# A change to a kernel

A Trainium2 kernel in raw Bass. Each change is traced through the code before it is run; then its result is given, and at the end why.

## The inputs

From the reference program:

~~~python
D_MODEL = 2048
BATCH = 1
SEQ = 256
DEPTH = 1
DEC_BATCH = 8
DEC_SEQ = 1
PAST_LEN = 2048
PAGE_SIZE = 128
A_HEADS = 12
A_HD = 64
A_W = A_HEADS * A_HD
BRANCHES = ((128, 1), (512, 4), (2048, 16))
MAX_WIN = max(w for w, _ in BRANCHES)
A_SCALE = A_HD ** -0.5
NUM_BUCKETS = 32
MAX_DISTANCE = MAX_WIN
POOL_WINDOWS = (2, 4, 8, 16)
POOL_G = len(POOL_WINDOWS)
POOL_W = D_MODEL - A_W
POOL_C = POOL_W // POOL_G
POOL_HIST = max(POOL_WINDOWS) - 1
IN_W = 3 * A_W + POOL_W
N_MEM = 256
X_HEADS = 4
X_HD = 128
X_W = X_HEADS * X_HD
X_SCALE = X_HD ** -0.5
N_GROUPS = 4
E_PER_GROUP = 8
N_EXPERTS = N_GROUPS * E_PER_GROUP
TOP_K = 2
D_EXPERT = 512
MOE_BLOCK = 128
EPS = 1e-6
kernel_name = "hymba_dilated_pool_hmoe_step"
~~~

The reference program's inputs, by name, type and shape:

~~~text
x_prompt: float32 [1, 256, 2048]
x_sample: float32 [8, 1, 2048]
cache_win_k: float32 [1, 8, 2048, 12, 64]
cache_win_v: float32 [1, 8, 2048, 12, 64]
state_pool: float32 [1, 8, 15, 1280]
cache_mem_k: float32 [1, 8, 256, 4, 128]
cache_mem_v: float32 [1, 8, 256, 4, 128]
mem_prompt: float32 [1, 256, 2048]
rel_bias: float32 [32, 12]
norm_mix_g: float32 [1, 2048]
w_in: float32 [1, 2048, 3584]
q_norm_g: float32 [1, 64]
k_norm_g: float32 [1, 64]
pool_w: float32 [1, 4, 320, 320]
pool_scale: float32 [1, 1280]
w_out: float32 [1, 2048, 2048]
norm_cross_g: float32 [1, 2048]
norm_mem_g: float32 [1, 2048]
w_cq: float32 [1, 2048, 512]
w_ck: float32 [1, 2048, 512]
w_cv: float32 [1, 2048, 512]
cq_norm_g: float32 [1, 128]
ck_norm_g: float32 [1, 128]
w_co: float32 [1, 512, 2048]
norm_ffn_g: float32 [1, 2048]
w_rg: float32 [1, 2048, 4]
b_rg: float32 [1, 4]
w_re: float32 [1, 2048, 32]
b_re: float32 [1, 32]
w_e_gate: float32 [1, 32, 2048, 512]
w_e_up: float32 [1, 32, 2048, 512]
w_e_down: float32 [1, 32, 512, 2048]
~~~

## The kernel

This version passes the check below. Parts that the changes do not touch are left out, as marked.

~~~python
from contextlib import ExitStack
import math
import numpy as np
import concourse.bass as bass
from concourse import mybir
F32 = mybir.dt.float32
I32 = mybir.dt.int32
U32 = mybir.dt.uint32
ALU = mybir.AluOpType
ACT = mybir.ActivationFunctionType
AX = mybir.AxisListType
P = 128
D = 2048
KT = D // P
SEQ = 256
PT = SEQ // P
NB = 8
TOK = SEQ + NB
H, HD = 12, 64
# ... lines 20 to 26 left out
WB = 2048
# ... lines 28 to 31 left out
NE = NG * EG
# ... lines 33 to 35 left out
BLK = 32
# ... lines 37 to 61 left out
VG = 3
# ... lines 63 to 118 left out
def hybrid_decoder_layer(nc, a):
    with ExitStack() as ctx:
        def sem(name):
            return ctx.enter_context(nc.semaphore(name))
# ... lines 123 to 127 left out
        xT = sb("xT", [P, KT, TOK])
        hreg = sb("hreg", [P, KT * TOK])
        Z = sb("Z", [P, 12576])
        qkm = sb("qkm", [P, 4096])
        ident = sb("ident", [P, P])
        tri = sb("tri", [P, P])
        ones = sb("ones", [P, P])
# ... lines 135 to 141 left out
        gE = sb("gE", [P, KT])
# ... lines 143 to 153 left out
        slot2 = ring[:, 2, :]
# ... lines 155 to 198 left out
        CQ, CO = WOUT + 4, WOUT + 5
# ... lines 200 to 222 left out
        s_flat = s_in[:].rearrange("p a b c -> p (a b c)")
        q_flat = psm[:, 1, 0:XH * NB * NB].rearrange("p (h x) -> p h x", h=XH)
        p_flat = s_flat[:, 0:2 * XH * NB * NB].rearrange("p (t h x) -> p t h x", t=2, h=XH)
# ... lines 226 to 228 left out
        x3 = Z[:, 0:3 * D].rearrange("p (t n) -> p t n", t=3)
        x3s = Z[:, 2 * D:2 * D + 512]
        xn = Z[:, 3 * D:6 * D].rearrange("p (t n) -> p t n", t=3)
        LT = wr[:].rearrange("p k n -> p (k n)")[0:36, 0:TOK]
# ... lines 233 to 239 stand in the diff
        eq = rt[:, 512:704].rearrange("p (s t j) -> p s t j", s=2, t=3)
        eqg = rt[:, 704:896].rearrange("p (s t j) -> p s t j", s=2, t=3)
# ... lines 242 to 247 stand in the diff
        VB, AB = pb[0:4], pb[4:8]
        ident_landed, memg_landed = sem("ident_landed"), sem("memg_landed")
        first_landed, const_landed = sem("first_landed"), sem("const_landed")
# ... lines 251 to 274 left out
        xv_landed = sem("xv_landed")
        wq_scaled = sem("wq_scaled")
        acc_done = sem("acc_done")
# ... lines 278 to 284 stand in the diff
        router_landed = sem("router_landed")
# ... lines 286 to 300 stand in the diff
        quarter_landed = sem("quarter_landed")
        LAST_LANDED = [16, 16, 16, 16 * (NE - 1)]
        cdr = a["const"]
# ... lines 304 to 309 left out
            assert i != CK
            eng.wait_ge(w_landed[i % 2], 16 * (i // 2 + i % 2))
        def v_at(name, j=0):
# ... lines 313 to 318 stand in the diff
            if i in (CK, CV):
                eng.wait_ge(v_filled, v_at(("ck", "cv")[i]))
            elif i < IN0 + 4:
                eng.wait_ge(v_filled, v_at("in", i - IN0))
# ... lines 323 to 326 left out
            elif i < CQ:
                eng.wait_ge(v_filled, v_at("out", 4 * (i - WOUT) + 3))
            elif i == CQ:
                eng.wait_ge(v_filled, v_at("cq", 3))
# ... lines 331 to 338 left out
        def _(sp):
            def big(i):
# ... lines 341 to 343 left out
                if IN0 <= i < POOLW:
                    n = i - IN0
                    src = a["w_in"][0][:, 512 * n:512 * n + 512].rearrange("(k p) n -> p k n", p=P)
                elif i == POOLW:
                    dst, src = pw, a["pool_w"][0].rearrange("g c d -> (g c) d").rearrange("(k p) d -> p k d", p=P)
                elif WOUT <= i < CQ:
                    n = i - WOUT
                    src = a["w_out"][0][:, 512 * n:512 * n + 512].rearrange("(k p) n -> p k n", p=P)
                else:
                    src = a[{CV: "w_cv", CQ: "w_cq", CO: "w_co"}[i]][0]
                    src = src.rearrange("(p k) n -> p k n", k=KT) if i == CV else src.rearrange("(k p) n -> p k n", p=P)
                    if i == CO:
                        dst = ring[:, i % 2, :].rearrange("p (k n) -> p k n", k=XH)
                sp.dma_start(dst, src).then_inc(w_landed[i % 2], 16)
# ... lines 358 to 368 left out
            sp.dma_start(b36[:, NG:36], a["b_re"].to_broadcast([P, NE])).then_inc(router_landed, 16)
            big(IN0)
            sp.wait_ge(v_freed, v_at("bias", 0))
            sp.dma_start(bias_dram[:, :], brow[0:H, :]).then_inc(brow_stored, 16)
            sp.wait_ge(brow_stored, 16)
            sp.wait_ge(v_freed, v_at("bias", 1))
# ... lines 375 to 392 left out
            sp.wait_ge(v_freed, v_at("in", 4))
            for dst, src in ((a["win_v_prompt"][0, 0].rearrange("(t p) h e -> p t (h e)", p=P), z[:, 0:2, 2 * AW:3 * AW]),
                             (a["win_v_sample"][0, :, WB - 1].rearrange("b h e -> b (h e)"), z[0:NB, 2, 2 * AW:3 * AW])):
                sp.dma_start(dst, src).then_inc(rows_stored, 16)
# ... lines 397 to 399 left out
            sp.wait_ge(v_filled, v_at("score", 11))
# ... lines 401 to 409 left out
            def gate_up(i, e, half):
                for m in range(2):
                    w = a[("w_e_gate", "w_e_up")[m]][0]
                    src = w[e] if isinstance(i, int) else w[bass.ds(e, 1)].rearrange("o k n -> (o k) n")
                    sp.dma_start(ring[:, half, 4096 * m:4096 * m + 4096].rearrange("p (k n) -> p k n", k=8),
                                 src.rearrange("(p k) n -> p k n", k=KT)[:, 8 * half:8 * half + 8, :])\
                        .then_inc(gu_landed[half], 16)
            def gate_up_quarter(e, half, q, landed):
                k, at = 8 * half + 4 * q, 2048 * q
                for m in range(2):
                    src = a[("w_e_gate", "w_e_up")[m]][0][e].rearrange("(p k) n -> p k n", k=KT)
                    sp.dma_start(ring[:, half, 4096 * m + at:4096 * m + at + 2048].rearrange("p (k n) -> p k n", k=4),
# ... lines 422 to 428 stand in the diff
                    sp.wait_ge(gu_used[half], i)
# ... lines 430 to 436 stand in the diff
            down(0, 0)
            sp.wait_ge(a_filled, a_at("xval", 3))
            sp.dma_start(down1[0], w1[:, 0:2]).then_inc(dn1_landed, 16)
            piece_used(sp, CO)
            gate_up(0, 0, 1)
            sp.dma_start(down1[1], w1[:, 2:4]).then_inc(dn1_landed, 16)
            for half in range(2):
                for q in range(2):
                    sp.wait_ge(*((gu_used[half], 1) if q else (first_quarter, half + 1)))
                    gate_up_quarter(1, half, q, gu_landed[half] if q else second_landed[half])
            with sp.Fori(2, NE - 1) as i:
                expert_weights(i, i)
            sp.wait_ge(gu_used[0], NE - 1)
            gate_up(NE - 1, NE - 1, 0)
            sp.wait_ge(gu_used[1], NE - 1)
# ... lines 452 to 458 stand in the diff
            sp.wait_ge(slots_ready, 1)
            n_over = sp.value_load(ov_i[0:1, OVB:OVB + 1], min_val=0, max_val=OVB)
            with sp.If(n_over > 0):
                with sp.Fori(NE, NBLK) as i:
                    expert_weights(i, sp.value_load(ov_i[0:1, bass.ds(i - NE, 1)], min_val=0, max_val=NE - 1))
            for n, t, hf in ((1, 0, 0), (2, 1, 0), (3, 0, 1), (5, 1, 1)):
                c = slice(1024 * hf, 1024 * hf + 1024)
                sp.wait_ge(x_final, n)
                sp.dma_start(a["y_prompt"][0, t * P:(t + 1) * P, c], x3[:, t, c]).then_inc(stored, 16)
# ... lines 468 to 475 left out
        def _(pool):
# ... lines 477 to 482 left out
            def key_rows(b):
# ... lines 484 to 487 left out
                pool.dma_start(qrep[:, b % 2], qs_dram[b:b + 1, :].to_broadcast([P, AW])).then_inc(key_landed[b % 2], 16)
# ... lines 489 to 495 left out
            for dst, src in ((rb[0:NBUCKET], a["rel_bias"]), (ohp[0:33], cc("ohp", 33)), (ohs[0:33], cc("ohs", 33)),
                             (tri[:], cc("tri")), (flip, cc("flip")), (moec[:], cc("moe")), (corr[:], cc("corr")),
                             (poolsc[:].rearrange("p g b -> p (g b)"), cc("pools")), (sel[:], cc("sel"))):
                pool.dma_start(dst, src).then_inc(const_landed, 16)
# ... lines 500 to 502 left out
            for i, g in enumerate(("q_norm_g", "k_norm_g")):
                pool.dma_start(gqk[:, i, :], a[g].to_broadcast([P, HD])).then_inc(const_landed, 16)
            pool.dma_start(gck[:, 0, :], a["ck_norm_g"].to_broadcast([P, XD])).then_inc(const_landed, 16)
            pool.dma_start(b36[:, 0:NG], a["b_rg"].to_broadcast([P, NG])).then_inc(const_landed, 16)
            pool.dma_start(gE[:], a["norm_ffn_g"][0].rearrange("(p k) -> p k", k=KT)).then_inc(const_landed, 16)
# ... lines 508 to 518 left out
            pool.wait_ge(v_filled, v_at("score", 11))
# ... lines 520 to 523 left out
            pool.wait_ge(v_freed, v_at("svals"))
# ... lines 525 to 535 left out
            pool.wait_ge(v_filled, v_at("out", KT - 1))
            memory_rows(1, 7, xv[7], xv_landed)
        @block.tensor
        def _(pe):
            nv = na = 0
            mm = nc.tensor.matmul
            turn = nc.tensor.transpose
# ... lines 543 to 579 left out
            turn(vbank("gains")[:, 0:NGAIN], grow, ident[0:NGAIN, 0:NGAIN]).then_inc(v_filled, 1)
            def memory_keys(tile, bk, filled):
                for k in range(KT):
                    if k % 4 == 0:
                        pe.wait_ge(ck_landed[k // 4], 16)
                    if k % 2 == 0:
                        pe.wait_ge(v_freed, v_at("mem", k // 2))
# ... lines 587 to 592 left out
            for k in range(KT):
# ... lines 594 to 596 left out
                turn(bk[:, SEQ:TOK], xraw[0:NB, 2, P * k:P * k + P], ident[0:NB, 0:NB]).then_inc(a_filled, 1)
# ... lines 598 to 600 left out
            mm(bk[0:H, 0:384], rb[0:33], ohp[0:33, :], start=True, stop=True).then_inc(v_filled, 1)
# ... lines 602 to 675 left out
            def value(p):
                pe.wait_ge(a_freed, a_at("turn", 2 * p + 1))
# ... lines 678 to 771 left out
            pe.wait_ge(v_freed, v_at("svals"))
# ... lines 773 to 796 left out
            def cross_query(h, bk=None, ks=range(KT)):
                bk = bk or vbank("cq")
                for k in ks:
                    if h == 0 and k == KT - 1:
                        pe.wait_ge(v_freed, v_at("out", KT - 1))
# ... lines 802 to 804 left out
            def query_sum(h):
# ... lines 806 to 809 left out
                mm(bk[:, 0:TOK], ones[:], sqq[h % 2], start=False, stop=True).then_inc(a_filled, 1)
# ... lines 811 to 875 left out
            turn(abank("xsturned")[:, 0:P], osb, ident[:]).then_inc(a_filled, 1)
# ... lines 877 to 879 left out
            wo = ring[:, CO % 2, :].rearrange("p (k n) -> p k n", k=XH)
            def route(k):
                pe.wait_ge(co_added, k + 1)
# ... lines 883 to 898 stand in the diff
                for h in range(XH):
                    last = mm(pb[o % 4][:, 0:TOK], wo[:, h, P * o:P * o + P], oT[:, h, :], start=(h == 0), stop=(h == XH - 1))
# ... lines 901 to 909 stand in the diff
            for t in range(3):
                n = P if t < 2 else NB
                last = mm(bk[0:n, t:t + 1], SUMS[1][0][:, P * t:P * t + n], ones[:, 0:1], start=True, stop=True)
            last.then_inc(v_filled, 1)
            pe.wait_ge(logits_copied, 1)
            bk = vbank("logits")
            for t in range(3):
# ... lines 917 to 951 stand in the diff
                    n = P if t < 2 else NB
                    last = nc.tensor.transpose(pb[2][:, P * t:P * t + n], gw[0:n, t].rearrange("p c j -> p (c j)"), ident[0:n, 0:n])
                last.then_inc(gt_filled, 1)
            def combine(blocks, t, banks=pb[4:8]):
                for c in range(4):
                    r = slice(32 * c, 32 * c + 32)
                    out, cols = (banks[c][:, :], slice(P * t, P * t + P)) if t < 2 else (banks[0][32 * c:32 * c + NB, :], slice(SEQ, TOK))
                    last = mm(out, GT[r, cols], yo[r, :], start=True, stop=True)
                last.then_inc(y_filled, 1)
            def combine_in_turn(blocks, t):
                if t == 0:
                    pe.wait_ge(yo_ready, blocks)
                    pe.wait_ge(gt_ready, blocks)
                if t < 2:
                    pe.wait_ge(y_added, 3 * (blocks - 1) + t)
# ... lines 967 to 982 left out
            def expert(i, last_of_all=False):
                first = isinstance(i, int) and i == 0
                pe.wait_ge(xt_ready, i + 1)
                if not first:
                    pe.wait_ge(hid_ready, i)
                second = isinstance(i, int) and i == 1
                for half in range(2):
                    in_two = second or last_of_all and half == 1
                    whole = (gu_landed[half], 32 * (i + 1))
                    pe.wait_ge(*((second_landed[half], 32) if second else (quarter_landed, 32) if in_two else whole))
                    w = ring[:, half, :].rearrange("p (m k n) -> p m k n", m=2, k=8)
                    for k8 in range(8):
                        if in_two and k8 == 4:
# ... lines 996 to 1025 stand in the diff
                    w = [down1[f // 2][:, f % 2] for f in range(4)]
                else:
                    pe.wait_ge(dn_landed, 16 * i)
                for f in range(4):
                    for c in range(4):
                        last = mm(pb[3][32 * c:32 * c + 32, :], aT[:, 32 * f:32 * f + 32], w[f][:, 512 * c:512 * c + 512],
# ... lines 1032 to 1042 stand in the diff
            n_over = pe.value_load(ov_i[0:1, OVB:OVB + 1], min_val=0, max_val=OVB)
            with pe.If(n_over > 0):
                pe.wait_ge(quarter_landed, 32)
# ... lines 1046 to 1050 left out
                pe.wait_ge(gt_ready, NBLK)
                pe.wait_ge(y_added, 3 * (NBLK - 1))
                pe.wait_ge(xt_ready, NBLK + 1)
                results(0)
                results(1)
            with pe.Else():
# ... lines 1057 to 1061 left out
                pe.wait_ge(gt_ready, NE)
                pe.wait_ge(last_landed[2], LAST_LANDED[2])
                last_down(1, (0, 1), pb[2])
                pe.wait_ge(y_added, 3 * (NE - 1))
# ... lines 1066 to 1072 left out
        def _(act):
            na = nroot = nsq = 0
            copy = nc.scalar.copy
# ... lines 1076 to 1084 left out
            def cache_part(n=1):
                nonlocal parts
                for _ in range(n):
                    b, kv, q = parts // 8, parts // 4 % 2, parts % 4
                    parts += 1
                    src = a[("cache_win_k", "cache_win_v")[kv]][0, b, 1:WB].rearrange("s h e -> s (h e)")
                    dst = a[("win_k_sample", "win_v_sample")[kv]][0, b, 0:WB - 1].rearrange("s h e -> s (h e)")
                    if q == 3:
                        act.dma_start(dst[2032:WB - 1], src[2032:WB - 1]).then_inc(copied, 16)
# ... lines 1094 to 1096 left out
            def square(out, src, **kw):
                nonlocal nsq
                nsq += 1
                nc.scalar.activation(out, src, ACT.Square, **kw).then_inc(squared, 1)
            def roots(src, dst):
# ... lines 1102 to 1104 left out
                nc.scalar.activation(dst, src, ACT.Sqrt).then_inc(root_ready, 1)
# ... lines 1106 to 1108 left out
            act.dma_start(ident[:], cc("ident")).then_inc(ident_landed, 16)
# ... lines 1110 to 1133 left out
            act.wait_ge(v_freed, v_at("ck"))
# ... lines 1135 to 1143 left out
            for n in range(5):
                width = 512 if n < 4 else 256
                if n == 3:
                    act.wait_ge(a_freed, na)
                    act.wait_ge(v_freed, v_at("in", 2))
# ... lines 1149 to 1222 left out
            for hf in range(2):
                bk = filled("sturn")
                for t, n in enumerate(DEC_ROWS):
                    src = bk[0:n, P * t:P * t + P].rearrange("p (i x) -> p i x", i=4)[:, :, 0:H].rearrange("p i (g s) -> p i g s", g=VG)
# ... lines 1227 to 1245 left out
            def query_square(h):
                act.wait_ge(v_filled, v_at("cq", h))
# ... lines 1248 to 1291 left out
            for t in range(2):
                last = copy(p_flat[:, t, :, 0:NB * NB:NB + 1], bk[:, t, :, 0:NB])
            freed(last)
            cross_turned(3)
            cross_value(2)
            cache_part()
            freed(copy(osb, filled("xsvals")[:, 0:XD]))
# ... lines 1299 to 1348 stand in the diff
            with act.If(n_over > 0):
                with act.Fori(NE - 1, NBLK) as i:
                    expert(i)
            with act.Else():
                expert(NE - 1, last_of_all=True)
                act.wait_ge(dn_used, NE)
                nc.scalar.copy(yo[0:64, :], pb[3][0:64, :]).then_inc(yo_ready, 1)
                act.wait_ge(dn_used, NE + 1)
                nc.scalar.copy(yo[64:P, :], pb[2][64:P, :]).then_inc(yo_ready, 1)
            act.wait_ge(x_final, 4)
            for c in range(4):
                act.dma_start(a["y_sample"][:, 0, 512 * c:512 * c + 512], x3s[32 * c:32 * c + NB, :]).then_inc(stored, 16)
        @block.vector
        def _(dve):
# ... lines 1363 to 1471 left out
            def enter(p):
                if p >= 2:
                    dve.wait_ge(a_filled, a_at("turn", 2 * (p - 2) + 1))
# ... lines 1475 to 1493 left out
            def pool_sums(tiles, levels, only_last=None):
                j0, n = tiles[0], len(tiles)
                link(TT(S0[:, 0:n, 1:UC], uT[:, j0:j0 + n, 1:UC], uT[:, j0:j0 + n, 0:UC - 1], ALU.add))
                for lv in range(1, levels):
                    src, dst = (S0, S1) if lv % 2 else (S1, S0)
# ... lines 1499 to 1563 left out
            TT(wr[:], wr[:], gT[:, 3 * KT:4 * KT].unsqueeze(2).to_broadcast([P, KT, 36]), ALU.mult).then_inc(wr_scaled, 1)
# ... lines 1565 to 1571 left out
            for o in range(KT):
                freed(TT(xT[:, o, :], filled("out")[:, 0:TOK], xT[:, o, :], ALU.add))
                if o == 2:
                    dve.wait_ge(a_filled, a_at("sel"))
                    V.memset(q_flat, 0.0)
                    V.memset(s_flat, 0.0).then_inc(own_zero, 1)
                if o:
                    add_squares(o - 1, SQ_OUT, 0)
                if o in (KT - 3, KT - 2):
                    piece_landed(dve, CQ)
                    for k in range(8 * (o - KT + 3), 8 * (o - KT + 3) + 8, 4):
                        w = wk(CQ)[:, k:k + 4, :]
                        TT(w, w, gT[:, 2 * KT + k:2 * KT + k + 4].unsqueeze(2).to_broadcast([P, 4, 512]), ALU.mult).then_inc(wq_scaled, 1)
            add_squares(KT - 1, SQ_OUT, 0)
            def query_norm(h):
                dve.wait_ge(v_filled, v_at("cq", h))
# ... lines 1588 to 1593 left out
            def cross_least(h):
                dve.wait_ge(v_filled, v_at("xscore", h))
# ... lines 1596 to 1630 left out
            V.tensor_copy(q_flat[:, :, 0:NB * NB:NB + 1], xqT[:, :, SEQ:TOK]).then_inc(qown_ready, 1)
# ... lines 1632 to 1636 left out
            assert nv == v_at("xscore", 3)
            dve.wait_ge(v_filled, v_at("xsscore"))
            V.tensor_reduce(st[:, 112:113], VB[(v_at("xsscore") - 1) % 4][:, 0:NM], AX.X, ALU.min).then_inc(s_biased, 1)
# ... lines 1640 to 1644 left out
            for o in range(KT):
                dve.wait_ge(co_filled, o + 1)
                TT(xT[:, o, :], pb[o % 4][:, 0:TOK], xT[:, o, :], ALU.add).then_inc(co_added, 1)
# ... lines 1648 to 1655 stand in the diff
            dve.wait_ge(v_freed, nv)
            dve.nop().then_inc(mean_ready, 1)
            rooted()
# ... lines 1659 to 1673 stand in the diff
                return x.to_broadcast([P, 3, n])
            bk = filled("logits")
            for t in range(3):
                n = P if t < 2 else NB
                last = V.scalar_tensor_tensor(out=L36[0:n, t, :], in0=bk[0:n, 36 * t:36 * t + 36], scalar=st[0:n, 9 + t:10 + t],
# ... lines 1679 to 1681 left out
            lg = L36[:, :, 0:NG]
            link(V.tensor_reduce(gmax, lg, AX.X, ALU.max))
            link(TT(ohg, lg, b(gmax, NG), ALU.is_equal))
            link(TT(ohg, ohg, moec[:, NE - NG:NE].unsqueeze(1).to_broadcast([P, 3, NG]), ALU.mult))
            link(V.tensor_reduce(cm, ohg, AX.X, ALU.max))
            link(TT(ohg, ohg, b(cm, NG), ALU.is_equal))
            link(V.tensor_scalar(pen, ohg, -NEG, NEG, ALU.mult, ALU.add))
            for t in range(3):
# ... lines 1690 to 1696 stand in the diff
            for t in range(3):
                last = V.max_index(top_i[:, t, :], best[:, t, :], le[:, t, :])
            link(last)
            link(TT(chosen, top_i[:, :, 0:2], no_token, ALU.add))
# ... lines 1701 to 1707 stand in the diff
            link(TT(before[:, 2 * NE:3 * NE], before[:, NE:2 * NE], pairs[:, 1, :], ALU.add))
            TT(before[:, 3 * NE:4 * NE], before[:, 2 * NE:3 * NE], pairs[:, 2, :], ALU.add).then_inc(pairs_ready, 1)
            TT(lg2, lg, b(gmax, NG), ALU.subtract).then_inc(exp_in, 1)
            TT(e2, m2, m1, ALU.subtract).then_inc(exp_in, 1)
            link(TT(first_of, pairs[:, :, 0:1], st[:, 9:12].unsqueeze(2), ALU.mult))
            FAR = 65536.0
            pos = filled("pos")
            p3 = pos[:, 0:96].rearrange("p (t n) -> p t n", t=3)
            TT(pick, counting, b(p3[:, :, 0:1], BLK), ALU.is_equal).then_inc(picked, 1)
            dve.wait_ge(picked, 1)
            TT(pick, pick, b(first_of, BLK), ALU.mult).then_inc(pick_ready, 1)
# ... lines 1719 to 1727 left out
            def weights_of_pairs():
                dve.wait_ge(exp_out, 1)
                link(V.tensor_reduce(gsum, lg2, AX.X, ALU.add))
                dve.wait_ge(exp_out, 2)
                link(V.reciprocal(pgrp, gsum))
                link(V.tensor_scalar(both, e2, 1.0, None, ALU.add))
                link(V.reciprocal(share, both))
                link(TT(gates[:, 0, :].unsqueeze(2), share, pgrp, ALU.mult))
                link(TT(gates[:, 1, :].unsqueeze(2), gates[:, 0, :].unsqueeze(2), e2, ALU.mult))
            def blocks_over():
                link(V.tensor_scalar(xo, cnt, float(BLK), None, ALU.is_gt))
                for j in range(2, -(-TOK // BLK)):
                    link(V.scalar_tensor_tensor(out=xo, in0=cnt, scalar=float(BLK * j), in1=xo, op0=ALU.is_gt, op1=ALU.add))
                link(TT(c2[0:NE, 0, :], xo[0:NE, :], ident[0:NE, 0:NE], ALU.mult))
                link(V.tensor_reduce(cm2[0:NE, 0, :], c2[0:NE, 0, :], AX.X, ALU.add))
# ... lines 1743 to 1749 stand in the diff
                link(TT(cmp, cmp, moec[:, NE:2 * NE], ALU.subtract))
                link(TT(full, full, cmp.unsqueeze(1).to_broadcast([P, 3, NE]), ALU.mult))
                for s, oh in enumerate((oh1, oh2)):
                    link(TT(c2, oh, full, ALU.mult))
                    link(V.tensor_reduce(cm2, c2, AX.X, ALU.add))
                    link(TT(slots[:, s, :], slots[:, s, :], cm2[:, :, 0], ALU.add))
                o3 = rt[0:1, 0:OVB * NE].rearrange("p (o e) -> p o e", o=OVB)
                link(TT(o3, moec[0:1, 2 * NE + 3:2 * NE + 3 + OVB].unsqueeze(2).to_broadcast([1, OVB, NE]),
                        xinc[0:1, :].unsqueeze(1).to_broadcast([1, OVB, NE]), ALU.is_ge))
                link(V.tensor_reduce(rt[0:1, 1400:1400 + OVB], o3, AX.X, ALU.add))
# ... lines 1760 to 1764 left out
            def choose(i):
                if not (isinstance(i, int) and i == 0):
                    dve.wait_ge(slots_moved, i)
                    dve.wait_ge(gw_ready, i)
                    dve.wait_ge(xe_filled, i)
# ... lines 1770 to 1772 left out
                if not (isinstance(i, int) and i == 0):
                    V.tensor_tensor(pick, eq[:, 0], eq[:, 1], ALU.add).then_inc(picked, 1)
                    dve.wait_ge(picked, i + 1)
                    V.tensor_tensor(pick, pick, st[:, 9:12].unsqueeze(2).to_broadcast([P, 3, BLK]), ALU.mult).then_inc(pick_ready, 1)
                V.tensor_scalar(slots[:], slots[:], -float(BLK), None, ALU.add).then_inc(slots_moved, 1)
            def weigh(i):
                V.tensor_tensor(eqg, eq, gates[:].unsqueeze(3).to_broadcast([P, 2, 3, BLK]), ALU.mult).then_inc(eqg_ready, 1)
                dve.wait_ge(eqg_ready, i + 1)
# ... lines 1781 to 1789 stand in the diff
                if t == 2:
                    last = V.tensor_tensor(x3s, banks[0][:, :], x3s, ALU.add)
                for c in range(4 if t < 2 else 0):
                    d = x3[:, t, 512 * c:512 * c + 512]
                    last = V.tensor_tensor(d, banks[c][:, :], d, ALU.add)
                last.then_inc(y_added, 1)
# ... lines 1796 to 1804 left out
            def expert(i, last_of_all=False):
                first = isinstance(i, int) and i == 0
# ... lines 1807 to 1810 left out
                if not last_of_all:
# ... lines 1812 to 1814 left out
                dve.wait_ge(hid_seq, 3 * i + 1)
                V.reciprocal(gr, gd).then_inc(hid_seq, 1)
                dve.wait_ge(hid_seq, 3 * i + 2)
# ... lines 1818 to 1832 stand in the diff
                expert(i)
            n_over = dve.value_load(ov_i[0:1, OVB:OVB + 1], min_val=0, max_val=OVB)
            with dve.If(n_over > 0):
                with dve.Fori(NE - 1, NBLK) as i:
                    expert(i)
            with dve.Else():
                expert(NE - 1, last_of_all=True)
# ... lines 1840 to 1863 left out
~~~

## The check

Each version is built for the chip and then run in the instruction-level simulator with its race detector on. The run must end, and the outputs must be finite and agree with the reference within bounds. A version can fail by a data race, a semaphore race, a deadlock, NaN or inf, wrong values, a read of memory that it has not written, or a refusal by the build. The simulator fills memory that was never written with NaN and refuses most reads of bytes that still belong to an earlier tile.

## Change 1, to the kernel above

~~~diff
--- before.py
+++ after.py
@@ -233,7 +233,7 @@
         xfree = xT[:].rearrange("p k t -> p (k t)")
         rt = xfree[:, 0:1600]
         xe = xfree[:, 1600:2112]
-        XT = xfree[:, 2112:2624].rearrange("p (j s) -> p j s", j=4)
+        XT = xfree[:, 2112:2624].rearrange("p (k s) -> p k s", k=KT)
         ge, gd, gr, hid, aT = (xfree[:, 2624 + 128 * i:2752 + 128 * i] for i in range(5))
         GT = xfree[:, 3264:3264 + TOK]
         yo = rt[:, 0:512]
@@ -242,6 +242,8 @@
         gw = rt[:, 896:1280].rearrange("p (t c j) -> p t c j", t=3, c=4)
         pick = rt[:, 1280:1376].rearrange("p (t j) -> p t j", t=3)
         rt2 = xfree[:, 3528:4224]
+        pairs, before = s_flat[:, 408:504], s_flat[:, 504:632]
+        group_exp, second_exp = s_flat[:, 686:698], s_flat[:, 698:701]
         over_cols = rt2[0:NE, 480:480 + NE]
         down1 = [r.rearrange("p (k n) -> p k n", k=2) for r in (qkm[:, :], hreg[:, 0:4096])]
         pb = [ctx.enter_context(nc.psum_tensor(f"pb{i}", [P, 512], F32)) for i in range(8)]
@@ -278,7 +280,7 @@
         q_ready, own_zero, qown_ready = sem("q_ready"), sem("own_zero"), sem("qown_ready")
         mem_stored = sem("mem_stored")
         co_filled, co_added = sem("co_filled"), sem("co_added")
-        back_filled, back_copied = sem("back_filled"), sem("back_copied")
+        back_filled, back_copied, sample_filled = sem("back_filled"), sem("back_copied"), sem("sample_filled")
         logits_filled, logits_copied = sem("logits_filled"), sem("logits_copied")
         xn_ready, over_done = sem("xn_ready"), sem("over_done")
         wr_scaled = sem("wr_scaled")
@@ -286,15 +288,15 @@
         exp_in, exp_out = sem("exp_in"), sem("exp_out")
         pairs_ready, over_cols_ready, over_filled = sem("pairs_ready"), sem("over_cols_ready"), sem("over_filled")
         slots_ready = sem("slots_ready")
-        pick_ready, xe_filled, xe_ready = sem("pick_ready"), sem("xe_filled"), sem("xe_ready")
+        pick_ready, xe_filled, xe_turned = sem("pick_ready"), sem("xe_filled"), sem("xe_turned")
         eq_ready, picked, slots_moved, eqg_ready = sem("eq_ready"), sem("picked"), sem("slots_moved"), sem("eqg_ready")
         gw_ready, gt_filled, gt_ready = sem("gw_ready"), sem("gt_filled"), sem("gt_ready")
         gu_landed, gu_used = [sem("gu_landed0"), sem("gu_landed1")], [sem("gu_used0"), sem("gu_used1")]
         first_quarter, second_landed = sem("first_quarter"), [sem("second_landed0"), sem("second_landed1")]
         dn_landed, dn1_landed, dn_used = sem("dn_landed"), sem("dn1_landed"), sem("dn_used")
-        xt_filled, xt_ready = sem("xt_filled"), sem("xt_ready")
+        xt_ready = sem("xt_ready")
         gate_exp, hid_seq, hid_ready = sem("gate_exp"), sem("hid_seq"), sem("hid_ready")
-        hidT_filled, hidT_ready = sem("hidT_filled"), sem("hidT_ready")
+        hidT_ready = sem("hidT_ready")
         yo_ready, y_filled, y_added = sem("yo_ready"), sem("y_filled"), sem("y_added")
         x_final, out_filled = sem("x_final"), sem("out_filled")
         last_landed = [sem(f"last_landed{i}") for i in range(3)] + [dn_landed]
@@ -313,6 +315,7 @@
             return nth(V_ORDER, name, j)
         def a_at(name, j=0):
             return nth(A_ORDER, name, j)
+        ROWS = [pb[5], pb[6], pb[v_at("pos") % 4], pb[4]]
         N_FIRST, N_CONST = 6, 18
         SQ_OUT, SQ_CQ, SQ_CO = 10, 10 + KT, 14 + KT
         def piece_used(eng, i):
@@ -422,7 +425,7 @@
                                  src[:, k:k + 4, :]).then_inc(landed, 16)
             def down(i, e):
                 src = a["w_e_down"][0][e] if isinstance(i, int) else a["w_e_down"][0][bass.ds(e, 1)].rearrange("o k n -> (o k) n")
-                sp.dma_start(slot2.rearrange("p (k n) -> p k n", k=4), src.rearrange("(k p) n -> p k n", p=P))\
+                sp.dma_start(slot2, src.rearrange("(p k) n -> p (k n)", k=4))\
                     .then_inc(dn_landed, 16)
             def expert_weights(i, e):
                 for half in range(2):
@@ -430,7 +433,7 @@
                     gate_up(i, e, half)
                 sp.wait_ge(dn_used, i)
                 down(i, e)
-            w1 = a["w_e_down"][0][1].rearrange("(k p) n -> p k n", p=P)
+            w1 = a["w_e_down"][0][1].rearrange("(p k) n -> p k n", k=4)
             piece_used(sp, CQ)
             gate_up(0, 0, 0)
             sp.wait_ge(v_filled, v_at("xsscore"))
@@ -452,7 +455,7 @@
             for q in range(2):
                 gate_up_quarter(NE - 1, 1, q, gu_landed[1] if q else quarter_landed)
             sp.wait_ge(dn_used, NE - 1)
-            w = a["w_e_down"][0][NE - 1].rearrange("(k p) n -> p k n", p=P)
+            w = a["w_e_down"][0][NE - 1].rearrange("(p k) n -> p k n", k=4)
             for q in range(4):
                 c, f = slice(1024 * (q // 2), 1024 * (q // 2) + 1024), slice(2 * (q % 2), 2 * (q % 2) + 2)
                 sp.dma_start(slot2.rearrange("p (k n) -> p k n", k=4)[:, f, c], w[:, f, c]).then_inc(last_landed[q], 16)
@@ -883,16 +886,17 @@
                 last = mm(pb[4][0:36, 0:TOK], wr[:, k, :], xT[:, k, :], start=(k == 0), stop=(k == KT - 1))
                 if k == KT - 1:
                     last.then_inc(logits_filled, 1)
-            def rows_back(j):
-                for t in range(3):
-                    n = P if t < 2 else NB
-                    if j:
-                        pe.wait_ge(back_copied, 3 * j - 2 + t)
-                    for i in range(4):
-                        last = turn(pb[5 + t][0:n, P * i:P * i + P], xT[:, 4 * j + i, P * t:P * t + n], ident[:])
-                    for i in range(4 if t == 2 and j else 0):
-                        last = mm(pb[7][32 * j:32 * j + NB, P * i:P * i + P], xT[:, 4 * j + i, SEQ:TOK], ident[:], start=True, stop=True)
-                    last.then_inc(back_filled, 1)
+            def rows_back(u):
+                j, t = u // 2, u % 2
+                if u >= 4:
+                    pe.wait_ge(xn_ready, u - 3)
+                for i in range(4):
+                    last = mm(ROWS[u % 4][:, P * i:P * i + P], xT[:, 4 * j + i, P * t:P * t + P], ident[:], start=True, stop=True)
+                last.then_inc(back_filled, 1)
+            def sample_rows_back(j):
+                for i in range(4):
+                    last = mm(pb[7][32 * j:32 * j + NB, P * i:P * i + P], xT[:, 4 * j + i, SEQ:TOK], ident[:], start=True, stop=True)
+                last.then_inc(sample_filled, 1)
             for o in range(KT):
                 if o >= 4:
                     pe.wait_ge(co_added, o - 3)
@@ -901,9 +905,8 @@
                 last.then_inc(co_filled, 1)
                 if o >= 2:
                     route(o - 2)
-                if o >= 5 and o % 4 == 1:
-                    rows_back((o - 5) // 4)
             route(KT - 2)
+            rows_back(0)
             route(KT - 1)
             pe.wait_ge(acc_done, 2 * KT - 2)
             bk = vbank("ssum")
@@ -917,35 +920,34 @@
                 n = P if t < 2 else NB
                 last = turn(bk[0:n, 36 * t:36 * t + 36], LT[:, P * t:P * t + n], ident[0:36, 0:36])
             last.then_inc(v_filled, 1)
-            rows_back(3)
+            rows_back(1)
+            sample_rows_back(0)
+            for j in range(1, 4):
+                rows_back(2 * j)
+                rows_back(2 * j + 1)
+                sample_rows_back(j)
             def keep_busy(n):
                 for _ in range(n):
                     mm(pb[4][:, 0:P], ident[:], ident[:], start=True, stop=True)
-            keep_busy(14)
             pe.wait_ge(pairs_ready, 1)
             bk = vbank("pos")
-            pairs, before = rt[:, 0:96], rt[:, 96:224]
             mm(bk[:, 0:128], ones[:], before, start=True, stop=False)
             mm(bk[:, 0:96], tri[:], pairs, start=False, stop=True).then_inc(v_filled, 1)
             keep_busy(9)
             all_emptied()
             pe.wait_ge(xn_ready, 12)
-            pe.wait_ge(back_copied, 12)
             def gather(i):
                 pe.wait_ge(pick_ready, i + 1)
                 if not (isinstance(i, int) and i == 0):
-                    pe.wait_ge(xt_ready, i)
+                    pe.wait_ge(xe_turned, i)
                 for t in range(3):
                     n = P if t < 2 else NB
+                    if t == 1 and not (isinstance(i, int) and i < 2):
+                        pe.wait_ge(y_added, 3 * i - 4)
                     for c in range(4):
                         last = mm(pb[0][32 * c:32 * c + 32, :], pick[0:n, t, :], xn[0:n, t, 512 * c:512 * c + 512],
                                   start=(t == 0), stop=(t == 2))
                 last.then_inc(xe_filled, 1)
-            def turn_rows(i):
-                pe.wait_ge(xe_ready, i + 1)
-                for j in range(4):
-                    last = nc.tensor.transpose(pb[0][:, P * j:P * j + P], xe[:, P * j:P * j + P], ident[:])
-                last.then_inc(xt_filled, 1)
             def turn_gates(i):
                 pe.wait_ge(gw_ready, i + 1)
                 for t in range(3):
@@ -996,30 +998,31 @@
                             pe.wait_ge(*whole)
                         k = 8 * half + k8
                         for c in range(4):
-                            last = mm(pb[1][32 * c:32 * c + 32, 0:256], XT[:, k % 4, 32 * (k // 4):32 * (k // 4) + 32],
+                            last = mm(pb[1][32 * c:32 * c + 32, 0:256], XT[:, k, :],
                                       w[:, :, k8, P * c:P * c + P], start=(k == 0), stop=(k == KT - 1))
                         if first and k8 == 3:
                             last.then_inc(first_quarter, 1)
                     last.then_inc(gu_used[half], 1)
+                    if first and half == 0:
+                        pe.wait_ge(over_cols_ready, 1)
+                        mm(pb[3][:, 0:NE], ones[0:NE, :], over_cols, start=True, stop=True).then_inc(over_filled, 1)
                     if not first:
                         combine_in_turn(i, half)
                 if last_of_all:
                     combine(i, 2, pb[0:1])
-                pe.wait_ge(hid_ready, i + 1)
-                nc.tensor.transpose(pb[2][:, 0:P], hid, ident[:]).then_inc(hidT_filled, 1)
                 if not last_of_all:
                     gather(i + 1)
                     if not first:
-                        pe.wait_ge(y_added, 3 * i - 1)
-                    turn_rows(i + 1)
-                    if not first:
                         combine_in_turn(i, 2)
+                if not first:
+                    pe.wait_ge(gt_ready, i)
+                turn_gates(i)
                 pe.wait_ge(hidT_ready, i + 1)
-                turn_gates(i)
                 if last_of_all:
                     return
                 w = [slot2[:, D * f:D * f + D] for f in range(4)]
                 if first:
+                    pe.wait_ge(over_done, 1)
                     pe.wait_ge(dn_landed, 16)
                 elif isinstance(i, int) and i == 1:
                     pe.wait_ge(dn1_landed, 2 * 16)
@@ -1032,11 +1035,8 @@
                                   start=(f == 0), stop=(f == 3))
                 last.then_inc(dn_used, 1)
             gather(0)
-            turn_rows(0)
-            pe.wait_ge(over_cols_ready, 1)
-            mm(pb[1][:, 0:NE], ones[0:NE, :], over_cols, start=True, stop=True).then_inc(over_filled, 1)
-            pe.wait_ge(over_done, 1)
             expert(0)
+            pe.wait_ge(back_copied, 3)
             expert(1)
             with pe.Fori(2, NE - 1) as i:
                 expert(i)
@@ -1299,50 +1299,47 @@
             cross_value(3)
             freed(copy(oT[:, :, SEQ:TOK], filled("xsturned")[:, 0:P].rearrange("p (h c) -> p h c", h=XH)[:, :, 0:NB]))
             assert na == len(A_ORDER)
-            def rows_back(j):
-                for t in range(3):
-                    n = P if t < 2 else NB
-                    act.wait_ge(back_filled, 3 * j + t + 1)
-                    copy(xn[0:n, t, :].rearrange("p (k m) -> p k m", k=KT)[:, :, 32 * j:32 * j + 32],
-                         pb[5 + t][0:n, :].rearrange("p (m k) -> p k m", k=KT)).then_inc(xn_ready, 1)
-                    if t < 2:
-                        copy(x3[:, t, 512 * j:512 * j + 512], pb[5 + t][:, :]).then_inc(back_copied, 1)
-                    else:
-                        copy(x3s[32 * j:32 * j + NB, :], pb[5 + t][32 * j:32 * j + NB, :]).then_inc(back_copied, 1)
+            def rows_back(u):
+                act.wait_ge(back_filled, u + 1)
+                copy(xn[:, u % 2, 512 * (u // 2):512 * (u // 2) + 512], ROWS[u % 4][:, :]).then_inc(xn_ready, 1)
+            def sample_rows_back(j):
+                act.wait_ge(sample_filled, j + 1)
+                copy(xn[0:NB, 2, 512 * j:512 * j + 512], pb[7][32 * j:32 * j + NB, :]).then_inc(xn_ready, 1)
+            def rows_kept():
+                for j in range(4):
+                    last = copy(x3s[32 * j:32 * j + NB, :], pb[7][32 * j:32 * j + NB, :])
+                last.then_inc(back_copied, 1)
+                act.wait_ge(xn_ready, 12)
+                for t in range(2):
+                    copy(x3[:, t, :], xn[:, t, :]).then_inc(back_copied, 1)
             nc.scalar.activation(st[:, 26:27], st[:, 25:26], ACT.Sqrt)
             for o in range(KT):
                 tile_square(o, co_added, o + 1, KT - 1)
                 if o in (0, 3, 6, 9, 12):
                     cache_part()
-                if o >= 5 and o % 4 == 1:
-                    rows_back((o - 5) // 4)
             act.wait_ge(logits_filled, 1)
             copy(LT, pb[4][0:36, 0:TOK]).then_inc(logits_copied, 1)
             roots(st[:, 3:6], st[:, 6:9])
-            rows_back(3)
+            for u in range(8):
+                rows_back(u)
+            for j in range(4):
+                sample_rows_back(j)
             assert parts == 8 * NB, parts
             act.wait_ge(exp_in, 1)
-            nc.scalar.activation(rt[:, 1380:1392], rt[:, 1380:1392], ACT.Exp).then_inc(exp_out, 1)
+            nc.scalar.activation(group_exp, group_exp, ACT.Exp).then_inc(exp_out, 1)
             act.wait_ge(exp_in, 2)
-            nc.scalar.activation(rt[:, 1392:1395], rt[:, 1392:1395], ACT.Exp).then_inc(exp_out, 1)
-            def rows_out(i):
-                act.wait_ge(xe_filled, i + 1)
-                nc.scalar.copy(xe, pb[0][:, :]).then_inc(xe_ready, 1)
+            nc.scalar.activation(second_exp, second_exp, ACT.Exp).then_inc(exp_out, 1)
+            rows_kept()
             def block_out(i):
                 act.wait_ge(dn_used, i + 1)
                 nc.scalar.copy(yo, pb[3][:, :]).then_inc(yo_ready, 1)
             def expert(i, last_of_all=False):
                 act.wait_ge(gu_used[1], i + 1)
                 nc.scalar.activation(ge, pb[1][:, 0:P], ACT.Exp, scale=-1.0).then_inc(gate_exp, 1)
-                act.wait_ge(hidT_filled, i + 1)
-                nc.scalar.copy(aT, pb[2][:, 0:P]).then_inc(hidT_ready, 1)
-                if not last_of_all:
-                    rows_out(i + 1)
                 act.wait_ge(gt_filled, i + 1)
                 nc.scalar.copy(GT, pb[2][:, 0:TOK]).then_inc(gt_ready, 1)
                 if not last_of_all:
                     block_out(i)
-            rows_out(0)
             with act.Fori(0, NE - 1) as i:
                 expert(i)
             n_over = act.value_load(ov_i[0:1, OVB:OVB + 1], min_val=0, max_val=OVB)
@@ -1648,8 +1645,7 @@
                 if o:
                     add_squares(o - 1, SQ_CO, KT - 1)
             add_squares(KT - 1, SQ_CO, KT - 1)
-            dve.wait_ge(back_filled, 6)
-            V.memset(rt[:, 260:368], 0.0)
+            V.memset(s_flat[:, 0:108], 0.0)
             bk = filled("ssum")
             V.tensor_scalar(st[:, 3:5], bk[:, 0:2], 1.0 / D, EPS, ALU.mult, ALU.add)
             freed(V.tensor_scalar(st[0:NB, 5:6], bk[0:NB, 2:3], 1.0 / D, EPS, ALU.mult, ALU.add))
@@ -1659,15 +1655,17 @@
             link(V.reciprocal(st[:, 9:12], st[:, 6:9]))
             def R(lo, n, r=rt):
                 return r[:, lo:lo + 3 * n].rearrange("p (t n) -> p t n", t=3)
-            L36 = R(260, 36)
-            pen, le, same, c1 = R(370, 4), R(384, NE), R(480, NE), R(576, NE)
-            lg2, e2, ohg, both, share, cm = R(1380, 4), R(1392, 1), R(864, 4), R(880, 1), R(884, 1), R(888, 1)
-            gmax, gsum, pgrp = R(892, 1), R(896, 1), R(900, 1)
-            oh1, oh2, full, c2 = R(0, NE, rt2), R(96, NE, rt2), R(192, NE, rt2), R(288, NE, rt2)
+            L36, pen, le = R(0, 36, s_flat), R(108, 4, s_flat), R(120, NE, s_flat)
+            same, c1 = R(480, NE), R(576, NE)
+            oh1, oh2, ohg = R(216, NE, s_flat), R(312, NE, s_flat), R(632, 4, s_flat)
+            gmax, gsum, pgrp = R(644, 1, s_flat), R(647, 1, s_flat), R(650, 1, s_flat)
+            lg2, e2 = R(686, 4, s_flat), R(698, 1, s_flat)
+            both, share, cm = R(701, 1, s_flat), R(704, 1, s_flat), R(707, 1, s_flat)
+            full, c2 = R(192, NE, rt2), R(288, NE, rt2)
             cnt, xo, xinc, cmp = rt2[:, 384:416], rt2[:, 416:448], rt2[:, 448:480], rt2[:, 512:544]
             cm2 = R(544, 1, rt2)
             counting = moec[:, 2 * NE + 3 + OVB:].unsqueeze(1).to_broadcast([P, 3, NE])
-            best, chosen, first_of = R(910, 8), R(936, 2), R(904, 1)
+            best, chosen, first_of = R(653, 8, s_flat), R(677, 2, s_flat), R(683, 1, s_flat)
             base = moec[:, NE:2 * NE].unsqueeze(1).to_broadcast([P, 3, NE])
             no_token = moec[:, 2 * NE:2 * NE + 3].unsqueeze(2).to_broadcast([P, 3, 2])
             def b(x, n):
@@ -1690,7 +1688,6 @@
                 last = TT(le[:, t, :].rearrange("p (g e) -> p g e", g=NG), L36[:, t, NG:36].rearrange("p (g e) -> p g e", g=NG),
                           pen[:, t, :].unsqueeze(2).to_broadcast([P, NG, EG]), ALU.add)
             link(last)
-            dve.wait_ge(back_filled, 12)
             for t in range(3):
                 last = V.max(best[:, t, :], le[:, t, :])
             link(last)
@@ -1701,7 +1698,7 @@
             TT(oh1, counting, b(chosen[:, :, 0:1], NE), ALU.is_equal)
             link(TT(oh2, counting, b(chosen[:, :, 1:2], NE), ALU.is_equal))
             m1, m2 = best[:, :, 0:1], best[:, :, 1:2]
-            pairs, before = R(0, NE), rt[:, 96:224]
+            pairs = R(408, NE, s_flat)
             link(TT(pairs, oh1, oh2, ALU.add))
             V.memset(before[:, 0:NE], 0.0)
             link(V.tensor_copy(before[:, NE:2 * NE], pairs[:, 0, :]))
@@ -1743,7 +1740,7 @@
                 V.tensor_scalar(over_cols, tri[0:NE, 0:NE], cm2[0:NE, 0, :], None, ALU.mult).then_inc(over_cols_ready, 1)
             def slots_over():
                 dve.wait_ge(over_filled, 1)
-                xb = pb[1]
+                xb = pb[3]
                 link(V.tensor_scalar(cmp, xb[:, 0:NE], float(BLK), float(NE * BLK - BLK) - FAR, ALU.mult, ALU.add))
                 link(TT(xinc, xb[:, 0:NE], xo, ALU.add))
                 dve.nop().then_inc(over_done, 1)
@@ -1781,9 +1778,11 @@
                 V.tensor_tensor(gw, eqg[:, 0].unsqueeze(2).to_broadcast([P, 3, 4, BLK]),
                                 eqg[:, 1].unsqueeze(2).to_broadcast([P, 3, 4, BLK]), ALU.add).then_inc(gw_ready, 1)
             def rows_in(i):
-                dve.wait_ge(xt_filled, i + 1)
-                V.tensor_tensor(XT.rearrange("p j (c s) -> p j c s", c=4), pb[0][:, :].rearrange("p (j c s) -> p j c s", j=4, c=4),
-                                gE[:].rearrange("p (c j) -> p j c", j=4).unsqueeze(3).to_broadcast([P, 4, 4, 32]),
+                dve.wait_ge(xe_filled, i + 1)
+                V.transpose(xe.rearrange("p (k s) -> p k s", k=KT), pb[0][:, :].rearrange("p (q k) -> p k q", k=KT))\
+                    .then_inc(xe_turned, 1)
+                dve.wait_ge(xe_turned, i + 1)
+                V.tensor_tensor(XT, xe.rearrange("p (k s) -> p k s", k=KT), gE[:].unsqueeze(2).to_broadcast([P, KT, BLK]),
                                 ALU.mult).then_inc(xt_ready, 1)
             def add_results(blocks, t, banks=pb[4:8]):
                 dve.wait_ge(y_filled, 3 * (blocks - 1) + t + 1)
@@ -1818,15 +1817,17 @@
                 V.tensor_tensor(gd, pb[1][:, 0:P], gr, ALU.mult).then_inc(hid_seq, 1)
                 dve.wait_ge(hid_seq, 3 * i + 3)
                 V.tensor_tensor(hid, pb[1][:, P:2 * P], gd, ALU.mult).then_inc(hid_ready, 1)
+                dve.wait_ge(hid_ready, i + 1)
+                V.transpose(aT.rearrange("p (f s) -> p f s", f=4), hid.rearrange("p (q f) -> p f q", f=4)).then_inc(hidT_ready, 1)
                 if not first:
                     add_results(i, 1)
                     add_results(i, 2, pb[0:1] if last_of_all else pb[4:8])
                 if not last_of_all:
                     rows_in(i + 1)
             choose(0)
+            rows_in(0)
             weights_of_pairs()
             blocks_over()
-            rows_in(0)
             slots_over()
             expert(0)
             with dve.Fori(1, NE - 1) as i:
~~~

### Trace

1. The hunks in order.
 - XT is re-viewed as (k s); its bytes stay xfree 2112:2624.
 - `pairs`, `before`, `group_exp` and `second_exp` move to s_flat.
 - Semaphores: `sample_filled` and `xe_turned` are added; `xt_filled`, `hidT_filled` and `xe_ready` go.
 - `ROWS` = pb[5], pb[6], pb[v_at("pos") % 4], pb[4].
 - The down weights load as (p k).
 - PE: `rows_back(u)` runs over eight units after routing, `sample_rows_back(j)` fills pb[7], `keep_busy(14)` goes and `keep_busy(9)` stays. The over matmul moves to pb[3], and the PE transposes of xe and hid go.
 - ACT: copies to xn, then `rows_kept`; `rows_out` and the aT copy go.
 - DVE: scratch moves to s_flat, two back_filled waits go, and `V.transpose` makes xe and aT.

2. Do the new layouts agree? Gather places columns 512c:512c+512 on partitions 32c..32c+31. Column 16q+k of block c is channel 512c+16q+k = 16(32c+q)+k. Reading pb[0] as (q k) -> k q and transposing 32x32 blocks puts channel 16p+k, with p = 32c+q, at XT[p, k, slot]. gE and the gate/up loads both use (p k) with k = 16, so they match. For hid, column 4q+f of block c is 4(32c+q)+f, which matches the (p k), k = 4, down loads, including `w1` and the last expert. The values agree.

3. Does the s_flat scratch overlap itself? L36 0:108, pen 108:120, le 120:216, oh1 216:312, oh2 312:408, pairs 408:504, before 504:632, ohg 632:644, gmax to gsum to pgrp 644:653, best 653:677, chosen 677:683, first_of 683:686, lg2 686:698, e2 698:701, both, share and cm 701:710. These are disjoint, and the Exp slices match lg2 and e2. The declaration of s_in is left out, so its width is not printed. The memset at 0:108 covers L36 before its partial third tile is read.

4. Can DVE overwrite xT while rows_back still reads it? The early scratch is in s_flat. The first printed writes to rt (`pick`) follow `filled("pos")`. PE issues the pos matmul after `sample_rows_back(3)`, and the Trainium skill's TensorE page states that MATMULs complete in program order. So every xT read is finished by then, and the removed back_filled waits are covered.

5. Are the banks of ROWS free at first use? `VB[(v_at("xsscore") - 1) % 4]` shows that v_at counts from one, so pos sits at (v-1) % 4 and ROWS[2] at v % 4. ssum, logits and pos occupy the other three of pb[0:4]. The co output in ROWS[2] was drained, since `route(KT - 1)` waits co_added 16. pb[4] held the routing logits, and `logits_copied` is awaited before u = 3. These first uses close.

6. Reuse of ROWS: u = 4 waits xn_ready 1, u = 5 waits 2, u = 6 waits 3, and u = 7 waits 4. Each covers the copy of unit u-4. ACT alone increments xn_ready, eight times for units and four for sample rows, in order. No ambiguous increment arises.

7. What follows u = 7 on pb[4]? PE issues `sample_rows_back(3)` into pb[7], then waits `pairs_ready` 1, writes the pos bank, and runs `keep_busy(9)`, which is `mm(pb[4][:, 0:P], ident[:], ident[:], start=True, stop=True)`. ACT reads unit 7 with `copy(xn[:, 1, 1536:2048], ROWS[3][:, :])`, the whole of pb[4], and signals xn_ready 8. Which wait orders that read before the keep-busy write? At this point PE has observed only xn_ready 4. `pe.wait_ge(xn_ready, 12)` and `all_emptied()` both come after `keep_busy(9)`.

8. Could pairs_ready carry ACT's progress? DVE increments it after the ssum, root, logits, maxima and one-hot chain. Its dependence on ACT is through the roots, which ACT issues before `for u in range(8): rows_back(u)`. The DVE exp_out waits are in `weights_of_pairs`, after pairs_ready. The deleted `dve.wait_ge(back_filled, 12)` would only have shown PE's progress, and what PE itself had already waited for, in any case. `vbank("pos")` takes a bank of VB; its body is left out, but the bank it recycles is handed back by DVE, not by these row copies. So neither route gives xn_ready 8.

9. Why did the earlier code not have this? Row units used pb[5], pb[6] and pb[7], and in this stretch ACT read from pb[4] only the logits, whose copy is awaited. Putting pb[4] in ROWS makes the old scratch bank live. The PSUM page says two engines in the same bank and quadrant at once collide, and a matmul also replaces columns 0:128 that ACT has yet to copy. On schedules where ACT lags, xn would receive identity sums.

10. Remaining places: does the moved over matmul deadlock? PE expert 0 needs xt_ready 1, which `rows_in(0)` gives before blocks_over. After half 0 it waits over_cols_ready and fills pb[3]; DVE slots_over reads it and gives over_done, which PE awaits before the down matmuls. This closes.

11. Gather: gather(i+1) waits xe_turned i+1, and y_added 3(i+1)-4 = 3i-1 for i >= 1. Trip i = 1 needs 2, and DVE's `add_results(1, 1)` supplies the second. Trip i = 2 needs 5, the second add of that trip. The combine at t = 2 then writes pb[4], drained by then.

12. aT and XT reuse: the DVE transposes follow gu_used of the same expert, which PE completes after the previous down matmuls. turn_gates on pb[2] waits gt_ready i. x3 and x3s are written by rows_kept, and `back_copied` 3 is awaited before expert(1) reuses pb[7]. These close.

13. Forecast: the fault met first is the unordered pair on pb[4], ACT's unit 7 read against `keep_busy(9)`. It precedes the experts and has no printed ordering. Wrong values would only follow from the same overlap, so a data race is forecast. The residual doubt lies in the left-out helper bodies.

Verdict before the run: it fails with a data race (chance of passing: 17 in 100).

### Result

The version failed with a data race.

~~~text
PsumBankConflict: PSUM bank conflict (core 0): Activation READ(pb4) and the earlier PE WRITE(pb4) both use PSUM bank 4, partitions 0-31, and nothing orders them: the earlier instruction is PE instruction #1719 and engine Activation is only synchronized with PE instructions through #1709.
Prior Instruction I-2444 :  PE Matmult out=[dt.float32@pb4_set:[[512, 128], [1, 128]]] in=[dt.float32@ident_set:[[128, 128], [1, 128]], dt.float32@ident_set:[[128, 128], [1, 128]]] start_tensor_calc=True stop_tensor_calc=True tile_size=(128, 128) tile_position=(0, 0) 
Current Instruction I-3707 : ACT TensorCopy wait:S[back_filled]>=8 out=[dt.float32@Z_set+9728:[[12576, 128], [1, 512]]] in=[dt.float32@pb4_set:[[512, 128], [1, 512]]]  update:S[xn_ready]++1
~~~

## Trying a fix

Step 7 of the trace already found this fault. The earlier `PE WRITE(pb4)`, #1719, is a 128-column `ident` product of `keep_busy(9)`; the ACT read waits `back_filled` 8, unit 7 in `ROWS[3]`. #1709 is how far ACT is synchronized with PE. PE must await `xn_ready` 8 before these writes.

~~~diff
--- before.py
+++ after.py
@@ -934,4 +934,5 @@
             mm(bk[:, 0:128], ones[:], before, start=True, stop=False)
             mm(bk[:, 0:96], tri[:], pairs, start=False, stop=True).then_inc(v_filled, 1)
+            pe.wait_ge(xn_ready, 8)
             keep_busy(9)
             all_emptied()
~~~

ACT alone increments `xn_ready` and in order, so count 8 proves that the copy of unit 7 has left pb[4]. Its `back_filled` 8 is issued by PE earlier, so the wait cannot form a cycle. The sample copies raise later counts on the same engine, so no ambiguous increment arises. The remaining risk is a second fault that this one hid, in the moved scratch, the new vector transposes or the reordered gather; the printed waits there appear to close. Chance of passing: 76 in 100.

The patched version passed the check.

The pass confirms that the added wait closes the pair on pb[4] and that no second fault stops the simulator's check; the patched version was not run on a chip. It cures the fault and gives up the overlap of the dummy matmuls with ACT's last row copies. "PE must await `xn_ready` 8" is too strong: aiming `keep_busy` at a bank outside `ROWS`, already read by DVE, would also be a place to mend.

## Why change 1 failed

The rule that decides the case is in the Trainium skill's PSUM page: a TensorE write and a ScalarE read of one bank and quadrant must be ordered, whichever columns they touch. Before the change the row copies came from pb[5] to pb[7] only. In this stretch ACT read only the routing logits from the scratch bank pb[4], and `logits_copied` covered that copy.

On a chip an overlap raises PSUM_COLLISION and spoils the read (not run).

The trace in hindsight. The forecast was right. Step 7 decided it, with step 8 excluding `pairs_ready` as a cover. Three slips leave the verdict unchanged. Step 1 puts all eight units after routing, but `rows_back(0)` stands before `route(KT - 1)`. Step 8 names only the roots as the dependence of `pairs_ready` on ACT; the logits transposes also wait for `logits_copied`, which ACT likewise gives before the row copies. Step 9 says "xn would receive identity sums", but each `keep_busy` matmul has `start=True`, so it overwrites with the identity itself and sums nothing. Step 3's extent of s_in and step 8's account of `vbank` rested on left-out lines. The pass of the patched version settles, for the simulator, the layouts, the s_flat scratch, the `xe_turned` chain and the moved over matmul.

To carry over. When a change adds a PSUM bank to a rotation of copies, find every other access to that bank, dummy matmuls included, and check that each is ordered against the copies out of it, by a wait of its own or through other engines.
